# Delta-rule group pipeline: the cumulative-gate rows are broadcast earlier and kept in SBUF, and the Gram, decay and output-gain stages are moved between steps and PSUM tensors

A Trainium2 kernel in raw Bass, reviewed for correctness before it was run.

## The reference

~~~python
import jax, jax.numpy as jnp
from jax import lax
import numpy as np
D_MODEL = 2048
BATCH = 1
SEQ = 256
DEPTH = 1
PLE_DIM = 256
EPS = 1e-6
GM_CHUNK = 128
GM_GROUP_DIM = 128
GM_GROUPS = D_MODEL // 256
GM_WIDTH = GM_GROUPS * GM_GROUP_DIM
DN_HEAD_DIM = 128
DN_HEADS = D_MODEL // DN_HEAD_DIM
DN_WIDTH = DN_HEADS * DN_HEAD_DIM
DN_CONV = 4
DN_CHUNK = 64
D_FF = ((-(-(8 * D_MODEL) // 3) + 255) // 256) * 256
IN_SIZES = (2 * GM_WIDTH, 3 * DN_WIDTH, DN_WIDTH, DN_HEADS, DN_HEADS, 2 * D_MODEL)
IN_WIDTH = sum(IN_SIZES)
IN_SPLIT_POINTS = tuple(int(c) for c in np.cumsum(IN_SIZES)[:-1])
kernel_name = "hybrid_gmlp_gated_deltanet_block"
def rms_norm(x, gain):
    xf = x.astype(jnp.float32)
    xf = xf * lax.rsqrt(jnp.mean(xf * xf, axis=-1, keepdims=True) + EPS)
    return (xf * gain.astype(jnp.float32)).astype(x.dtype)
def l2norm(x):
    return x * lax.rsqrt(jnp.sum(x * x, axis=-1, keepdims=True) + EPS)
def chunked_spatial_gating(uv, v_gain, w_s, b_s):
    b, s, _ = uv.shape
    u, v = jnp.split(uv, 2, axis=-1)
    v = rms_norm(v, v_gain)
    v = v.reshape(b, s // GM_CHUNK, GM_CHUNK, GM_GROUPS, GM_GROUP_DIM)
    causal = jnp.tril(jnp.ones((GM_CHUNK, GM_CHUNK), dtype=bool))
    w = jnp.where(causal[None], w_s, 0.0)
    sv = jnp.einsum('gts,bnsgc->bntgc', w, v) + jnp.transpose(b_s)[None, None, :, :, None]
    return u * sv.reshape(b, s, GM_WIDTH)
def causal_short_conv(x, w):
    c = x.shape[-1]
    y = lax.conv_general_dilated(
        x, w[:, None, :].astype(x.dtype), window_strides=(1,),
        padding=((DN_CONV - 1, 0),), dimension_numbers=('NWC', 'WIO', 'NWC'),
        feature_group_count=c)
    return jax.nn.silu(y)
def gated_delta_rule(q, k, v, g, beta):
    out_dtype = v.dtype
    f32 = jnp.float32
    b, s, h, dk = q.shape
    dv = v.shape[-1]
    n = s // DN_CHUNK
    q = l2norm(q.astype(f32)) * (dk ** -0.5)
    k = l2norm(k.astype(f32))
    v = v.astype(f32)
    def chunks(t):
        t = t.reshape((b, n, DN_CHUNK, h) + t.shape[3:])
        return jnp.moveaxis(t, 3, 1)
    q, k, v = chunks(q), chunks(k), chunks(v)
    g = jnp.cumsum(chunks(g.astype(f32)), axis=-1)
    beta = chunks(beta.astype(f32))
    tril = jnp.tril(jnp.ones((DN_CHUNK, DN_CHUNK), dtype=bool))
    strict = jnp.tril(jnp.ones((DN_CHUNK, DN_CHUNK), dtype=bool), -1)
    diff = g[..., :, None] - g[..., None, :]
    decay = jnp.where(tril, jnp.exp(jnp.where(tril, diff, 0.0)), 0.0)
    k_beta = k * beta[..., None]
    m = jnp.where(strict, jnp.einsum('bhnid,bhnjd->bhnij', k_beta, k) * decay, 0.0)
    rhs = jnp.concatenate([v * beta[..., None], k_beta * jnp.exp(g)[..., None]], axis=-1)
    sol = lax.linalg.triangular_solve(m, rhs, left_side=True, lower=True, unit_diagonal=True)
    u_c, w_c = sol[..., :dv], sol[..., dv:]
    qk = jnp.einsum('bhnid,bhnjd->bhnij', q, k) * decay
    g_last = g[..., -1]
    q_dec = q * jnp.exp(g)[..., None]
    k_tail = k * jnp.exp(g_last[..., None] - g)[..., None]
    def step(state, xs):
        qk_i, u_i, w_i, qd_i, kt_i, gl_i = xs
        v_new = u_i - jnp.einsum('bhcd,bhde->bhce', w_i, state)
        o = jnp.einsum('bhcd,bhde->bhce', qd_i, state) + jnp.einsum('bhij,bhje->bhie', qk_i, v_new)
        state = state * jnp.exp(gl_i)[..., None, None] + jnp.einsum('bhcd,bhce->bhde', kt_i, v_new)
        return state, o
    xs = tuple(jnp.moveaxis(t, 2, 0) for t in (qk, u_c, w_c, q_dec, k_tail, g_last))
    state0 = jnp.zeros((b, h, dk, dv), f32)
    _, o = lax.scan(step, state0, xs)
    o = jnp.transpose(o, (1, 0, 3, 2, 4)).reshape(b, s, h, dv)
    return o.astype(out_dtype)
def setup_inputs(seed: int = 0) -> dict:
    key = jax.random.key(seed)
    ks = jax.random.split(key, 24)
    f32 = jnp.float32
    def normal(k, shape, scale):
        return jax.random.normal(k, shape, f32) * scale
    def gain(k, shape):
        return 1.0 + 0.02 * jax.random.normal(k, shape, f32)
    L = DEPTH
    x = jax.random.normal(ks[0], (BATCH, SEQ, D_MODEL), f32)
    p = jax.random.normal(ks[1], (DEPTH, BATCH, SEQ, PLE_DIM), f32)
    norm_mix = gain(ks[2], (L, D_MODEL))
    w_in = normal(ks[3], (L, D_MODEL, IN_WIDTH), D_MODEL ** -0.5)
    gm_v_norm = gain(ks[4], (L, GM_WIDTH))
    gm_w_s = normal(ks[5], (L, GM_GROUPS, GM_CHUNK, GM_CHUNK), GM_CHUNK ** -0.5)
    gm_b_s = 1.0 + 0.1 * jax.random.normal(ks[6], (L, GM_GROUPS, GM_CHUNK), f32)
    dn_conv_w = normal(ks[7], (L, DN_CONV, 3 * DN_WIDTH), DN_CONV ** -0.5)
    dn_a_log = jnp.log(jax.random.uniform(ks[8], (L, DN_HEADS), f32, 1.0, 16.0))
    dt = jnp.exp(jax.random.uniform(ks[9], (L, DN_HEADS), f32, np.log(1e-3), np.log(1e-1)))
    dn_dt_bias = dt + jnp.log(-jnp.expm1(-dt))
    dn_out_norm = gain(ks[10], (L, DN_HEAD_DIM))
    w_branch_a = normal(ks[11], (L, GM_WIDTH, D_MODEL), GM_WIDTH ** -0.5)
    w_branch_b = normal(ks[12], (L, DN_WIDTH, D_MODEL), DN_WIDTH ** -0.5)
    w_out = normal(ks[13], (L, D_MODEL, D_MODEL), D_MODEL ** -0.5)
    norm_ffn = gain(ks[14], (L, D_MODEL))
    w_gate_up = normal(ks[15], (L, D_MODEL, 2 * D_FF), D_MODEL ** -0.5)
    w_down = normal(ks[16], (L, D_FF, D_MODEL), D_FF ** -0.5)
    ple_norm = gain(ks[17], (L, D_MODEL))
    w_ple_gate = normal(ks[18], (L, D_MODEL, D_MODEL), D_MODEL ** -0.5)
    w_ple_proj = normal(ks[19], (L, PLE_DIM, D_MODEL), PLE_DIM ** -0.5)
    norm_final = gain(ks[20], (D_MODEL,))
    return {"x": x, "p": p, "norm_mix": norm_mix, "w_in": w_in, "gm_v_norm": gm_v_norm,
            "gm_w_s": gm_w_s, "gm_b_s": gm_b_s, "dn_conv_w": dn_conv_w, "dn_a_log": dn_a_log,
            "dn_dt_bias": dn_dt_bias, "dn_out_norm": dn_out_norm, "w_branch_a": w_branch_a,
            "w_branch_b": w_branch_b, "w_out": w_out, "norm_ffn": norm_ffn, "w_gate_up": w_gate_up,
            "w_down": w_down, "ple_norm": ple_norm, "w_ple_gate": w_ple_gate,
            "w_ple_proj": w_ple_proj, "norm_final": norm_final}
def reference(x, p, norm_mix, w_in, gm_v_norm, gm_w_s, gm_b_s, dn_conv_w, dn_a_log, dn_dt_bias,
              dn_out_norm, w_branch_a, w_branch_b, w_out, norm_ffn, w_gate_up, w_down,
              ple_norm, w_ple_gate, w_ple_proj, norm_final):
    b, s, _ = x.shape
    for i in range(DEPTH):
        h = rms_norm(x, norm_mix[i])
        proj = h @ w_in[i]
        gm_uv, dn_qkv, dn_z, dn_beta, dn_a, gate_logits = jnp.split(proj, IN_SPLIT_POINTS, axis=-1)
        y_a = chunked_spatial_gating(jax.nn.gelu(gm_uv, approximate=False), gm_v_norm[i], gm_w_s[i], gm_b_s[i])
        qkv = causal_short_conv(dn_qkv, dn_conv_w[i])
        q, k, v = jnp.split(qkv, 3, axis=-1)
        q = q.reshape(b, s, DN_HEADS, DN_HEAD_DIM)
        k = k.reshape(b, s, DN_HEADS, DN_HEAD_DIM)
        v = v.reshape(b, s, DN_HEADS, DN_HEAD_DIM)
        beta = jax.nn.sigmoid(dn_beta)
        g = -jnp.exp(dn_a_log[i].astype(jnp.float32)) * jax.nn.softplus(
            dn_a.astype(jnp.float32) + dn_dt_bias[i].astype(jnp.float32))
        o = gated_delta_rule(q, k, v, g, beta)
        o = rms_norm(o, dn_out_norm[i]) * jax.nn.silu(dn_z.reshape(b, s, DN_HEADS, DN_HEAD_DIM))
        y_b = o.reshape(b, s, DN_WIDTH)
        gate_a, gate_b = jnp.split(jax.nn.sigmoid(gate_logits), 2, axis=-1)
        merged = gate_a * (y_a @ w_branch_a[i]) + gate_b * (y_b @ w_branch_b[i])
        x = x + merged @ w_out[i]
        h = rms_norm(x, norm_ffn[i])
        f_gate, f_up = jnp.split(h @ w_gate_up[i], 2, axis=-1)
        x = x + (jax.nn.silu(f_gate) * f_up) @ w_down[i]
        ple_gate = jax.nn.sigmoid(rms_norm(x, ple_norm[i]) @ w_ple_gate[i])
        x = x + ple_gate * (p[i] @ w_ple_proj[i])
    return rms_norm(x, norm_final)
_drawn_inputs = setup_inputs
def setup_inputs(seed=0):
    import zlib
    import numpy as np
    out = dict(_drawn_inputs(seed))
    spreads = {}
    factors = {'norm_mix': 3.931,
     'gm_v_norm': 34.712,
     'dn_out_norm': 38.169,
     'norm_ffn': 13.637,
     'ple_norm': 200.0,
     'norm_final': 23.832,
     'gm_b_s': 4.299,
     'w_ple_gate': 21.872,
     'p': 8.0,
     'w_ple_proj': 8.0}
    for name, (base, spread) in spreads.items():
        noise = np.random.default_rng([zlib.crc32(name.encode()), seed]).standard_normal(out[name].shape)
        drawn = base * np.exp(spread * noise) if base else spread * noise
        out[name] = __import__('jax').numpy.asarray(drawn.astype(out[name].dtype))
    for name, factor in factors.items():
        out[name] = (out[name] * factor).astype(out[name].dtype)
    return out
~~~

## The kernel before

This version passed the check below.

Parts that the change does not touch are left out, as marked.

~~~python
import numpy as np
import concourse.bass as bass
from concourse import mybir
F32 = mybir.dt.float32
F32R = mybir.dt.float32r
ACT = mybir.ActivationFunctionType
ALU = mybir.AluOpType
ds = bass.ds
P = 128
SEQ = 256
D = 2048
TILES = SEQ // P
KD = D // P
HEADS = 16
GROUP = 4
NGROUPS = HEADS // GROUP
GM = 1024
GMT = GM // P
FF = 5632
KF = FF // P
PLE = 256
COLS = 512
HALF_K = 2
RING = 4
LEAD = 3
EPS = 1e-6
BIG = 1e30
HID = D // P // HALF_K
HGM = GM // P // HALF_K
HFF = KF // HALF_K
NB = D // COLS
FB = FF // COLS
BLK_U, BLK_V, BLK_Q, BLK_K, BLK_DV, BLK_Z, BLK_GA, BLK_GB = 0, 2, 4, 8, 12, 16, 20, 24
C_MIX, C_FFN, C_PLE, C_FIN, C_GMV, C_DNO, C_CONV = 0, 16, 32, 48, 64, 72, 73
NCOL = C_CONV + 4 * 48
PLAN = [("qkv", 4, 3 * HID, (2, 1)), ("uv", 1, 4 * HID, (2, 2)), ("z", 2, 2 * HID, (1, 1)),
# ... lines 37 to 44 left out
TOTAL = _h
# ... lines 46 to 50 left out
def build(nc, win, wba, wa, wb, wo, wgu, wd, wpg, wpp, xT_d, pT_d, cols_d, hv_d, gmw_d, gmb_d, out_d):
    scratch_m = nc.dram_tensor("inv_in", (8, 4, 32, 32), F32, kind="Internal").ap()
    scratch_x = nc.dram_tensor("inv_out", (8, 4, 8, 4, 32), F32, kind="Internal").ap()
# ... lines 54 to 60 left out
    def sem(name):
        return nc.alloc_semaphore(name)
# ... lines 63 to 73 left out
    conv = [shared(f"conv_{c}", [P, GROUP, SEQ], F32, 16 + 4 * n) for n, c in enumerate("qkv")]
    kn = shared("kn", [P, GROUP, SEQ], F32, 32)
    vbeta = shared("vbeta", [P, 8, P], F32, 36)
    kbeg = shared("kbeg", [P, GROUP, P], F32, 40)
    ktail = shared("ktail", [P, GROUP, P], F32, 42)
    qdec = shared("qdec", [P, GROUP, P], F32, 44)
    negm = shared("negm", [P, 8, P], F32, 46)
    qkT = shared("qkT", [P, 8, P], F32, 50)
    inv = shared("inv", [P, 8, P], F32, 54)
    invT = shared("invT", [P, 8, P], F32, 58)
# ... lines 84 to 88 left out
    diagT = shared("diagT", [P, 8, 32], F32, 70)
    diag = shared("diag", [P, 8, 32], F32, 73)
    vnew = shared("vnew", [P, 8, P], F32, 74)
    p32 = shared("p32", [P, 8, 32], F32, 78)
    p64 = shared("p64", [64, 8, 64], F32, 79)
    nwT = shared("nwT", [P, GROUP, P], F32, 81)
    state = shared("state", [P, GROUP, P], F32, 83)
    vg = shared("vg", [P, TILES, GM], F32, 16)
    uT = shared("uT", [P, GMT, SEQ], F32, 28)
    gmw = shared("gmw", [P, GMT, P], F32, 62)
    gmb = shared("gmb", [P, GMT, P], F32, 66)
    ytmp = shared("ytmp", [P, GMT, SEQ], F32, 16)
    wba_sb = shared("wba_sb", [P, KD, 48], F32, 62)
    g1 = shared("g1", [48, SEQ], F32, 71)
    g2 = shared("g2", [48, SEQ], F32, 72)
    praw = shared("praw", [P, PLE // P, SEQ], F32, 70)
    mask_m = shared("mask_m", [P, P], F32, 85)
    mask_q = shared("mask_q", [P, P], F32, 85.5)
    bg = shared("bg", [80, SEQ], F32, 86)
    ident = shared("ident", [P, P], F32, 87)
# ... lines 109 to 119 left out
    R = at("R", [P, SEQ], F32)
# ... lines 121 to 134 left out
    acc = [nc.alloc_psum_tensor(f"acc{n}", [P, 2, COLS], F32) for n in range(2)]
    ps = [nc.alloc_psum_tensor(f"ps{n}", [P, 2, COLS], F32) for n in range(2)]
# ... lines 137 to 140 left out
    psv = [heads(x, SEQ) for x in psf]
    psq = [heads(x, P) for x in psf]
    raw_in = [sem(f"raw_in{n}") for n in range(RING)]
    hi_done, lo_done, half_used = sem("hi_done"), sem("lo_done"), sem("half_used")
# ... lines 145 to 154 left out
    convv_silu = sem("convv_silu")
    qk_sq, sel_done, g_out = sem("qk_sq"), sem("sel_done"), sem("g_out")
    qk_len, qk_mean, k_inv, k_rooted, k_diag_done, k_rows_out = (sem("qk_len"), sem("qk_mean"), sem("k_inv"), sem("k_rooted"),
                                                                 sem("k_diag_done"), sem("k_rows_out"))
    k_normed, diff_done, decay_done, qdec_done = sem("k_normed"), sem("diff_done"), sem("decay_done"), sem("qdec_done")
    gram_m_out, gram_q_out, negm_done, qkT_done = sem("gram_m_out"), sem("gram_q_out"), sem("negm_done"), sem("qkT_done")
    kT_out, vT_out, k_scaled, v_scaled = sem("kT_out"), sem("vT_out"), sem("k_scaled"), sem("v_scaled")
    m_stored, m_in, x_inv, x_stored, invT_placed, inv_zero = (sem("m_stored"), sem("m_in"), sem("x_inv"), sem("x_stored"),
                                                           sem("invT_placed"), sem("inv_zero"))
    merge_out, merge_act, merge_dve = sem("merge_out"), sem("merge_act"), sem("merge_dve")
    delta_out, delta_act, delta_dve = sem("delta_out"), sem("delta_act"), sem("delta_dve")
    o_len, o_mean, o_root, o_diag, o_rows, ps_free = (sem("o_len"), sem("o_mean"), sem("o_root"), sem("o_diag"), sem("o_rows"),
                                                      sem("ps_free"))
    o_gained, diagT_in, eye_made, diag_turned = sem("o_gained"), sem("diagT_in"), sem("eye_made"), sem("diag_turned")
    gm_masked, v_gelu, v_mean, v_root, v_normed = sem("gm_masked"), sem("v_gelu"), sem("v_mean"), sem("v_root"), sem("v_normed")
    u_scaled, u_gelu, sv_out, sv_biased, ya_dve, ya_hi, ya_lo = (sem("u_scaled"), sem("u_gelu"), sem("sv_out"), sem("sv_biased"),
                                                               sem("ya_dve"), sem("ya_hi"), sem("ya_lo"))
    z_scaled, z_silu, z_gated, yb_hi, yb_lo = sem("z_scaled"), sem("z_silu"), sem("z_gated"), sem("yb_hi"), sem("yb_lo")
    gate_scaled, gate_sig, mix_prod, mix_hi, mix_lo = sem("gate_scaled"), sem("gate_sig"), sem("mix_prod"), sem("mix_hi"), sem("mix_lo")
# ... lines 174 to 180 left out
    def load_half(sp, src, row, h, n):
        if not (isinstance(h, int) and h < RING):
            sp.wait_ge(lo_done, h - RING + 1)
        sp.dma_start(raw[:, n % RING], src[ds(row, P), :].rearrange("p (k n) -> p k n", k=HALF_K)).then_inc(raw_in[n % RING], 16)
    def split_hi(act, phase, i, n):
# ... lines 186 to 189 left out
        if not (isinstance(h, int) and h < RING):
            act.wait_ge(half_used, h - RING + 1)
        nc.scalar.activation(whi[:, s], raw[:, s], ACT.Copy).then_inc(hi_done, 1)
    def split_lo(dve, phase, i, n):
        h, s = half_of(phase, i, n + LEAD), (n + LEAD) % RING
# ... lines 195 to 198 left out
    def use_half(pe, phase, i, n, buf, first, last, kt0, xhi, xlo, rows=False):
        s = n % RING
        pe.wait_ge(lo_done, half_of(phase, i, n) + 1)
        for kt in range(HALF_K):
# ... lines 203 to 211 left out
            else:
                for m in range(4):
# ... lines 214 to 217 left out
                    mm = nc.tensor.matmul(o, wl, xhi[:, k], start=False, stop=end, skip_group_check=True)
        mm.then_inc(half_used, 1)
    def acc_free(pe, phase, i, buf, n):
        u = use_of(phase, i, buf, n)
# ... lines 222 to 235 left out
    with nc.Block() as block:
# ... lines 237 to 291 left out
        def _(pool):
# ... lines 293 to 323 left out
            INV_STEPS = 63
# ... lines 325 to 344 left out
            v0 += NGROUPS * INV_STEPS
            pool.wait_ge(x_stored, 64 * NGROUPS)
            pool.dma_start(gmw[:], gmw_d).then_inc(gm_in, 16)
            pool.dma_start(gmb[:].rearrange("p g n -> p (g n)"), gmb_d.to_broadcast([P, GM])).then_inc(gm_in, 16)
            pool.wait_ge(merge_out, 4 * NGROUPS - 3)
            pool.wait_ge(diag_turned, NGROUPS)
            pool.dma_start(praw[:], pT_d).then_inc(p_in, 16)
            pool.wait_ge(gm_in, 32)
# ... lines 353 to 393 left out
        def _(pe):
# ... lines 395 to 425 left out
            def x_part(c):
                return lambda: pe.wait_ge(x0_lo, c + 1)
            x_part(0)()
            def tok_tile(ap, h, m):
                return ap[:, h, m * P:(m + 1) * P]
            def columns(src, n, signal):
                for h in range(GROUP):
                    for m in range(TILES):
                        c = 8 * n + 2 * h + m
                        last = mm(psf[0][:, c:c + 1], tok_tile(src, h, m), ones[:, 0:1], start=True, stop=True)
                last.then_inc(signal, 1)
            def rows(src, signal):
                for b in range(2):
                    last = mm(ps[0][:, b], ones[:], piece(src, b).rearrange("p h n -> p (h n)"), start=True, stop=True)
                last.then_inc(signal, 1)
            def k_columns(g):
                pe.wait_ge(qk_sq, 2 * g + 1)
                columns(t[1], 1, qk_len)
            def k_rows(g):
                pe.wait_ge(k_diag_done, g + 1)
                rows(t[1], k_rows_out)
            def q_columns(g):
                pe.wait_ge(qk_sq, 2 * g + 2)
                pe.wait_ge(negm_done, g + 1)
                columns(t[0], 0, qk_len)
            def grams(g):
                pe.wait_ge(ps_free, g + 1)
                pe.wait_ge(sel_done, g + 1)
                for h in range(GROUP):
                    last = mm(psv[1][:, h], selg[32:48, h:h + 1].to_broadcast([16, P]), bg[32:48, :], start=True, stop=True)
                last.then_inc(g_out, 1)
                pe.wait_ge(k_normed, g + 1)
                for m in range(TILES):
                    for h in range(GROUP):
                        last = mm(psq[0][:, 4 * m + h], tok_tile(kn, h, m), tok_tile(kn, h, m), start=True, stop=True)
                last.then_inc(gram_m_out, 1)
            def transpose_k(g):
                pe.wait_ge(diff_done, 2 * g + 2)
                for m in range(TILES):
                    for h in range(GROUP):
                        last = nc.tensor.transpose(psq[1][:, 4 * m + h], tok_tile(kn, h, m), ident[:])
                last.then_inc(kT_out, 1)
            def gram_q(g):
                pe.wait_ge(conv_silu, 2 * g + 2)
                pe.wait_ge(k_scaled, 2 * g + 2)
                for m in range(TILES):
                    for h in range(GROUP):
                        last = mm(psq[1][:, 4 * m + h], tok_tile(kn, h, m), tok_tile(conv[0], h, m), start=True, stop=True)
                last.then_inc(gram_q_out, 1)
            def q_gram_columns(g):
                gram_q(g)
                q_columns(g)
            def transpose_v(d):
                pe.wait_ge(convv_silu, d + 1)
                pe.wait_ge(qkT_done, d + 1)
                for m in range(TILES):
                    for h in range(GROUP):
                        last = nc.tensor.transpose(psq[1][:, 4 * m + h], tok_tile(conv[2], h, m), ident[:])
                last.then_inc(vT_out, 1)
            PAIRS = ((0, 32), (64, 96))
            def merge32_a(d):
                pe.wait_ge(diagT_in, 16 * (d + 1))
                pe.wait_ge(qk_mean, 2 * d + 2)
                carry_wait(pe)
                for a, (top, low) in enumerate(PAIRS):
                    for x in range(8):
                        last = mm(ps[0][top:top + 32, a, 32 * x:32 * x + 32], negm[low:low + 32, x, top:top + 32],
                                  diagT[low:low + 32, x], start=True, stop=True)
                last.then_inc(merge_out, 1)
            def merge32_b(d):
# ... lines 496 to 499 left out
                for a, (top, low) in enumerate(PAIRS):
                    for x in range(8):
                        last = mm(ps[1][top:top + 32, a, 32 * x:32 * x + 32], diag[top:top + 32, x],
                                  p32[top:top + 32, x], start=True, stop=True)
                for x in range(8):
                    last = mm(ps[1][32:64, 0, 256 + 32 * x:288 + 32 * x], p32[0:32, x], diag[0:32, x], start=True, stop=True)
# ... lines 506 to 520 left out
            def first_tile(d):
                pe.wait_ge(merge_dve, 4 * d + 4)
                for h in range(GROUP):
                    last = mm(psq[1][:, h], invT[:, h], vbeta[:, h], start=True, stop=True)
                last.then_inc(delta_out, 1)
                for h in range(GROUP):
                    last = mm(psq[1][:, 4 + h], kbeg[:, h], invT[:, 4 + h], start=True, stop=True)
                last.then_inc(delta_out, 1)
            def carry(d):
                pe.wait_ge(delta_act, 3 * d + 1)
                for h in range(GROUP):
                    last = mm(psq[0][:, h], ktail[:, h], vnew[:, h], start=True, stop=True)
                last.then_inc(delta_out, 1)
            def second_tile(d):
                pe.wait_ge(delta_dve, 2 * d + 2)
                for h in range(GROUP):
                    mm(psq[0][:, 4 + h], invT[:, 4 + h], vbeta[:, 4 + h], start=True, stop=False)
                    last = mm(psq[0][:, 4 + h], nwT[:, h], state[:, h], start=False, stop=True)
                last.then_inc(delta_out, 1)
            def outputs(d):
                pe.wait_ge(delta_act, 3 * d + 2)
                pe.wait_ge(qdec_done, d + 1)
                for h in range(GROUP):
                    mm(psv[1][:, h, 0:P], vnew[:, h], qkT[:, h], start=True, stop=True)
                    mm(psv[1][:, h, P:SEQ], vnew[:, 4 + h], qkT[:, 4 + h], start=True, stop=False)
                    last = mm(psv[1][:, h, P:SEQ], state[:, h], qdec[:, h], start=False, stop=True)
                last.then_inc(delta_out, 1)
            def o_columns(d, g=None):
                pe.wait_ge(delta_act, 3 * d + 3)
                if g is not None:
                    pe.wait_ge(k_normed, g + 1)
                columns(t[2], 2, o_len)
            def o_row(d):
                pe.wait_ge(o_diag, d + 1)
                rows(t[2], o_rows)
            FINISH = {3: transpose_v, 5: merge32_a, 6: merge32_b, 7: merge64_a, 8: merge64_b, 9: first_tile, 10: carry,
                      11: second_tile, 12: outputs}
            START = {15: grams, 18: transpose_k, 22: q_gram_columns}
            def stages(d, g, n0):
                steps = {}
                def put(n, f, *a):
                    if n0 <= n < n0 + HID:
                        steps.setdefault(n - n0, []).append(lambda: f(*a))
                if d is not None:
                    for n, f in FINISH.items():
                        put(n, f, d)
                    put(13, o_columns, d, g)
                    put(14, o_row, d)
                if g is not None:
                    put(11, k_columns, g)
                    put(12, k_rows, g)
                    for n, f in START.items():
                        put(n, f, g)
                return steps
            def group(g, d, extra=({}, {}), last=({}, {})):
                for p, buf, use in ((0, 0, 0), (1, 1, 0), (2, 0, 1)):
                    after = {n: (lambda fs: lambda: [f() for f in fs])(fs) for n, fs in stages(d, g, p * HID).items()}
                    if p < 2:
                        after.update(extra[p])
                        for n, f in last[p].items():
                            after[n] = (lambda a, b: lambda: (a(), b()))(after[n], f) if n in after else f
                    gemm("qkv", g, p * HID, HID, buf, use, ahi, alo, after=after)
            group(0, None, extra=({1: x_part(1), 3: x_part(2), 5: lambda: (x_part(3)(), first_sum()), 6: beta_a},
                                  {}), last=({}, {4: tok_columns}))
            with pe.Fori(1, NGROUPS) as g:
                group(g, g - 1)
            def spatial():
                pe.wait_ge(v_normed, TILES)
                pe.wait_ge(gm_masked, 1)
                pe.wait_ge(ps_free, NGROUPS + 1)
                for x in range(GMT):
                    for m in range(TILES):
                        last = mm(psv[x // 4][:, x % 4, m * P:(m + 1) * P], vg[:, m, x * P:(x + 1) * P], gmw[:, x], start=True, stop=True)
                last.then_inc(sv_out, 1)
            for p, buf in ((0, 0), (1, 1)):
# ... lines 596 to 609 left out
            def operand_ready(done, last):
                return lambda: pe.wait_ge(done, last)
            pe.wait_ge(mix_lo, 6)
            gemm("out", 0, 0, HID, 0, 0, mhi, mlo, after={5: operand_ready(mix_lo, 8)})
# ... lines 614 to 651 left out
        def _(act):
# ... lines 653 to 659 left out
            def x_hi(c):
                act.wait_ge(x0_gain, c + 1)
                f(ahi[:, 4 * c:4 * c + 4], t[2 * (c % 2)][:], ACT.Copy).then_inc(x0_hi, 1)
            def x_square(q):
                act.wait_ge(x_in[q // 2], 16)
# ... lines 665 to 674 left out
            def silu_qk(c, p, g):
# ... lines 676 to 678 left out
                f(t[c][:], conv[c][:], ACT.Square).then_inc(qk_sq, 1)
            def silu_k(g):
                silu_qk(1, 0, g)
            def silu_q(g):
                silu_qk(0, 1, g)
            def k_root(d):
                act.wait_ge(k_inv, d + 1)
                f(length[:, 1], length[:, 1], ACT.Sqrt).then_inc(k_rooted, 1)
            def g_exp(d):
                act.wait_ge(g_out, d + 1)
                f(vnew[:, 4:8], psv[1][:, :, P:SEQ], ACT.Exp).then_inc(decay_done, 1)
            def decay_m(d):
                act.wait_ge(diff_done, 2 * d + 1)
                f(negm[:], negm[:], ACT.Exp, scale=-1.0).then_inc(decay_done, 1)
            def decay_q(d):
                act.wait_ge(diff_done, 2 * d + 2)
                f(qkT[:], qkT[:], ACT.Exp).then_inc(decay_done, 1)
            def silu_v(d):
                act.wait_ge(conv_done, 12 * d + 12)
                f(conv[2][:], conv[2][:], ACT.Silu).then_inc(convv_silu, 1)
            def copy_p32(d):
                act.wait_ge(merge_out, 4 * d + 1)
                for a, top in enumerate((0, 64)):
                    f(p32[top:top + 32], heads(ps[0][top:top + 32, a, 0:256], 32), ACT.Copy).then_inc(merge_act, 1)
                act.wait_ge(diag_turned, d + 1)
                for a in range(2):
                    part = slice(32 * a, 32 * a + 32)
                    f(inv[part, :, part], diag[part], ACT.Copy).then_inc(merge_act, 1)
            def copy_inv(d):
                act.wait_ge(merge_out, 4 * d + 2)
                f(inv[32:64, :, 0:32], heads(ps[1][32:64, 0, 256:512], 32), ACT.Copy).then_inc(merge_act, 1)
            def copy_v0(d):
                act.wait_ge(delta_out, 5 * d + 1)
                f(vnew[:, 0:4], psq[1][:, 0:4], ACT.Copy).then_inc(delta_act, 1)
            def copy_v1(d):
                act.wait_ge(delta_out, 5 * d + 4)
                f(vnew[:, 4:8], psq[0][:, 4:8], ACT.Copy).then_inc(delta_act, 1)
            def square_o(d):
                act.wait_ge(delta_out, 5 * d + 5)
                f(t[2][:], psv[1], ACT.Square).then_inc(delta_act, 1)
            def o_rt(d):
                act.wait_ge(o_mean, 2 * d + 2)
                f(length[:, 2], length[:, 2], ACT.Sqrt).then_inc(o_root, 1)
            def store_m(g):
                act.wait_ge(negm_done, g + 1)
                carry_wait(act)
                for a in range(4):
                    act.dma_start(scratch_m[:, a].rearrange("x i j -> i x j"),
                                  negm[32 * a:32 * a + 32, :, 32 * a:32 * a + 32]).then_inc(m_stored, 16)
            def load_m(g):
                act.wait_ge(m_stored, 64 * (g + 1))
                carry_wait(act)
# ... lines 731 to 736 left out
                for q in range(4):
                    act.dma_start(scratch_x[:, :, :, q].rearrange("x a c i -> (x a) c i"),
                                  blk_xT[32 * q:32 * q + 32]).then_inc(x_stored, 16)
            def load_diag(d):
                act.wait_ge(x_stored, 64 * (d + 1))
                carry_wait(act)
                act.dma_start(diagT[:], scratch_x.rearrange("x a c q i -> (a c q) x i")).then_inc(diagT_in, 16)
            FINISH = {2: (silu_v,), 3: (store_x,), 4: (load_diag,), 6: (copy_p32,), 7: (copy_inv,), 10: (copy_v0,), 12: (copy_v1,),
                      13: (square_o,), 14: (o_rt,)}
            START = {10: (silu_k,), 12: (k_root,), 16: (g_exp, decay_m, decay_q), 17: (store_m,), 18: (load_m,), 21: (silu_q,)}
            def beta_g():
                act.wait_ge(ba_dve, 1)
                f(bg[0:16, :], g1[0:16, :], ACT.Sigmoid).then_inc(ba_act, 1)
                f(hv[32:48, 2:3], hv[32:48, 1:2], ACT.Exp).then_inc(ba_act, 1)
                act.wait_ge(ba_dve, 3)
                f(g2[32:48, :], g2[32:48, :], ACT.Exp, scale=-1.0).then_inc(ba_act, 1)
                act.wait_ge(ba_act, 3)
                f(g2[32:48, :], g2[32:48, :], ACT.Ln, bias=1.0).then_inc(ba_act, 1)
            def tails():
                act.wait_ge(ba_dve, 7)
                f(bg[64:80, 0:P], bg[32:48, 0:P], ACT.Exp, bias=bg[32:48, P - 1:P], scale=-1.0).then_inc(ba_act, 1)
            def tok_exp():
                act.wait_ge(tok_done, 2)
                f(tok[:, 3], tok[:, 1], ACT.Exp).then_inc(tok_eg, 1)
            for n in range(3 * HID):
                split_hi(act, "qkv", 0, n)
                if n < 3:
                    x_square(2 * n + 2)
                    x_square(2 * n + 3)
                if n == 6:
                    root(0)
                if n == 8:
                    beta_g()
                if n == 11:
                    tails()
                if n == 14:
                    tok_exp()
                for stage in START.get(n, ()):
                    stage(0)
            with act.Fori(1, NGROUPS) as g:
                for n in range(3 * HID):
                    split_hi(act, "qkv", g, n)
                    for stage in FINISH.get(n, ()):
                        stage(g - 1)
                    for stage in START.get(n, ()):
                        stage(g)
            def v_block(b):
                acc_full(act, "uv", 0, HID * (b + 1))
                if b == 0:
                    act.wait_ge(qdec_done, NGROUPS)
                    act.wait_ge(gram_q_out, NGROUPS)
                for m in range(TILES):
                    x = f(vg[:, m, COLS * b:COLS * (b + 1)], acc[b][:, m], ACT.Gelu, scale=rcol[:, m:m + 1])
                    x.then_inc(v_gelu, 1)
                    if m == TILES - 1:
                        act.wait_ge(v_gelu, 4 * b + 3)
                        act.sem_inc(acc_read[b], 1)
                    else:
                        act.wait_ge(v_gelu, 4 * b + 2 * m + 1)
                    f(t[2][:, 0:2].rearrange("p a n -> p (a n)"), vg[:, m, COLS * b:COLS * (b + 1)], ACT.Square,
                      accum_out=vsum[:, b, m:m + 1]).then_inc(v_gelu, 1)
                    act.wait_ge(v_gelu, 4 * b + 2 * m + 2)
            def u_block(b):
                act.wait_ge(ps_free, NGROUPS + 1)
                for j in range(2):
                    act.wait_ge(u_scaled, 2 * b + j + 1)
# ... lines 803 to 814 left out
            for j in range(2):
                act.wait_ge(ya_dve, j + 1)
                f(yahi[:, 4 * j:4 * j + 4], ytmp[:, 4 * j:4 * j + 4], ACT.Copy).then_inc(ya_hi, 1)
            act.wait_ge(p_in, 16)
            f(phi[:], praw[:], ACT.Copy).then_inc(p_hi, 1)
            with act.Fori(0, 2) as i:
                for b in range(2):
# ... lines 822 to 825 left out
                    for j in range(2):
                        act.wait_ge(z_gated, 4 * i + 2 * b + j + 1)
                        f(tiles(ybhi, 2 * i + b, j), piece(t[1], j), ACT.Copy).then_inc(yb_hi, 1)
            with act.Fori(0, NB) as i:
                for b in range(2):
# ... lines 831 to 835 left out
                for j in range(2):
                    act.wait_ge(mix_prod, 6 * i + 5 + j)
                    f(tiles(mhi, i, j), piece(t[2], j), ACT.Copy).then_inc(mix_hi, 1)
            def residual(n, phase, halves):
                s = res[n]
                with act.Fori(0, 2) as i:
                    for b in range(2):
# ... lines 843 to 848 left out
                        for j in range(2):
                            act.wait_ge(s["gain"], 4 * i + 2 * b + j + 1)
                            f(tiles(ahi, 2 * i + b, j), piece(t[0], j), ACT.Copy).then_inc(s["hi"], 1)
            residual(0, "out", HID)
            def ffn(i, first=False):
# ... lines 854 to 861 left out
                for j in range(2):
                    act.wait_ge(ff_prod, 2 * i + j + 1)
                    f(tiles(fhi, i, j), piece(t[2], j), ACT.Copy).then_inc(ff_hi, 1)
            ffn(0, first=True)
            with act.Fori(1, FB) as i:
# ... lines 867 to 888 left out
        def _(dve):
# ... lines 890 to 924 left out
            def convolve(c, p, g, pair):
                for tap in range(4):
                    for n in range(2):
# ... lines 928 to 933 left out
                        else:
                            dve.wait_ge(conv_mac, 36 * g + 12 * p + 6 * pair + 2 * (tap - 1) + n + 1)
                            ins = v.scalar_tensor_tensor(y, src, w, y, ALU.mult, ALU.add)
                        ins.then_inc(conv_done if tap == 3 else conv_mac, 1)
            def conv_a(c, p):
                return lambda g: convolve(c, p, g, 0)
            def conv_b(c, p):
                return lambda g: convolve(c, p, g, 1)
            def k_mean(g):
                dve.wait_ge(qk_len, 2 * g + 1)
                x = length[:, 1]
                v.tensor_scalar(x, psf[0][:, 8:16], EPS, None, ALU.add).then_inc(qk_mean, 1)
                dve.wait_ge(qk_mean, 2 * g + 1)
                v.reciprocal(x, x).then_inc(k_inv, 1)
            def q_mean(g):
                dve.wait_ge(qk_len, 2 * g + 2)
                v.tensor_scalar(length[:, 0], psf[0][:, 0:8], EPS, P * EPS, ALU.add, ALU.mult).then_inc(qk_mean, 1)
            def diagonal(c, signal):
                v.tensor_tensor(t[c][:].rearrange("p h (m n) -> p (h m) n", n=P), over(ident[:], 8), bc(length[:, c], P),
                                ALU.mult).then_inc(signal, 1)
            def k_diag(g):
                dve.wait_ge(k_rooted, g + 1)
                diagonal(1, k_diag_done)
            def norm_k(g):
                dve.wait_ge(k_rows_out, g + 1)
                v.tensor_tensor(kn[:], psv[0], conv[1][:], ALU.mult).then_inc(k_normed, 1)
            def decay_q(g):
                dve.wait_ge(conv_silu, 2 * g + 2)
                v.tensor_tensor(qdec[:], conv[0][:, :, P:SEQ], vnew[:, 4:8, :], ALU.mult).then_inc(qdec_done, 1)
            def token(k, m, h, d):
                return tok[:, k, m, ds(GROUP * d + h, 1)]
            def tokens(k, m, d):
                return bc(tok[:, k, m, ds(GROUP * d, GROUP)], P)
            def diff_m(d):
                dve.wait_ge(decay_done, 3 * d + 1)
                for m in range(TILES):
                    for h in range(GROUP):
                        x = v.scalar_tensor_tensor(negm[:, 4 * m + h], psv[1][:, h, m * P:(m + 1) * P], token(1, m, h, d), mask_m[:],
                                                   ALU.subtract, ALU.max)
                x.then_inc(diff_done, 1)
            def diff_q(d):
                for m in range(TILES):
                    for h in range(GROUP):
                        x = v.scalar_tensor_tensor(qkT[:, 4 * m + h], psv[1][:, h, m * P:(m + 1) * P], token(1, m, h, d), mask_q[:],
                                                   ALU.subtract, ALU.min)
                x.then_inc(diff_done, 1)
            def make_negm(d):
                dve.wait_ge(gram_m_out, d + 1)
                dve.wait_ge(decay_done, 3 * d + 2)
                for m in range(TILES):
                    for h in range(GROUP):
                        x = v.scalar_tensor_tensor(negm[:, 4 * m + h], psq[0][:, 4 * m + h], token(4, m, h, d), negm[:, 4 * m + h],
                                                   ALU.mult, ALU.mult)
                x.then_inc(negm_done, 1)
            def scale_v(d):
                dve.wait_ge(vT_out, d + 1)
                for m in range(TILES):
                    v.tensor_tensor(vbeta[:, 4 * m:4 * m + 4], psq[1][:, 4 * m:4 * m + 4], tokens(0, m, d), ALU.mult).then_inc(v_scaled, 1)
            def scale_k(d):
                dve.wait_ge(kT_out, d + 1)
                v.tensor_tensor(ktail[:], psq[1][:, 0:4], tokens(2, 0, d), ALU.mult).then_inc(k_scaled, 1)
                v.tensor_tensor(kbeg[:], psq[1][:, 4:8], tokens(3, 1, d), ALU.mult).then_inc(k_scaled, 1)
            def make_qkT(d):
                dve.wait_ge(gram_q_out, d + 1)
                dve.wait_ge(decay_done, 3 * d + 3)
                v.tensor_tensor(qkT[:], psq[1], qkT[:], ALU.mult).then_inc(qkT_done, 1)
            def turn_diag(d):
                dve.wait_ge(diagT_in, 16 * (d + 1))
                v.transpose(diag[:].rearrange("p x i -> p (x i)"), diagT[:].rearrange("p x i -> p (x i)")).then_inc(diag_turned, 1)
            def copy_invT32(d):
                dve.wait_ge(merge_out, 4 * d + 2)
                for a, (top, low) in enumerate(((0, 32), (64, 96))):
                    v.tensor_copy(invT[top:top + 32, :, low:low + 32], heads(ps[1][top:top + 32, a, 0:256], 32)).then_inc(merge_dve, 1)
            def copy_p64(d):
                dve.wait_ge(merge_out, 4 * d + 3)
                v.tensor_copy(p64[:], heads(ps[0][0:64, 0], 64)).then_inc(merge_dve, 1)
            def copy_invT64(d):
                dve.wait_ge(merge_out, 4 * d + 4)
                v.tensor_copy(invT[0:64, :, 64:128], heads(ps[0][0:64, 1], 64)).then_inc(merge_dve, 1)
            def copy_nwT(d):
                dve.wait_ge(delta_out, 5 * d + 2)
                v.tensor_scalar(nwT[:], psq[1][:, 4:8], -1.0, None, ALU.mult).then_inc(delta_dve, 1)
            def copy_state(d):
                dve.wait_ge(delta_out, 5 * d + 3)
                v.tensor_copy(state[:], psq[0][:, 0:4]).then_inc(delta_dve, 1)
            def o_inv(d):
                dve.wait_ge(o_len, d + 1)
                v.scalar_tensor_tensor(length[:, 2], psf[0][:, 16:24], 1.0 / P, length[:, 0], ALU.mult, ALU.add).then_inc(o_mean, 1)
                dve.wait_ge(o_mean, 2 * d + 1)
                v.reciprocal(length[:, 2], length[:, 2]).then_inc(o_mean, 1)
                dve.wait_ge(delta_act, 3 * d + 3)
                v.tensor_scalar(oT[:, ds(GROUP * d, GROUP)], psv[1], cols[:, C_DNO:C_DNO + 1], None, ALU.mult).then_inc(o_gained, 1)
            def o_diagonal(d):
                dve.wait_ge(o_root, d + 1)
                diagonal(2, o_diag)
            def norm_o(d):
                dve.wait_ge(o_gained, d + 1)
                dve.wait_ge(o_rows, d + 1)
                o = oT[:, ds(GROUP * d, GROUP)]
                v.tensor_tensor(o, o, psv[0], ALU.mult).then_inc(ps_free, 1)
            def select_heads(g):
                v.tensor_copy(selg[32:48, :], ident[32:48, ds(32 + GROUP * g, GROUP)]).then_inc(sel_done, 1)
            FINISH = {0: (make_qkT, conv_a(2, 2)), 1: (conv_b(2, 2),), 4: (scale_v,), 5: (turn_diag,), 7: (copy_invT32,), 8: (copy_p64,),
                      9: (copy_invT64,), 10: (copy_nwT,), 11: (copy_state,), 14: (o_inv, o_diagonal), 15: (norm_o,)}
            START = {11: (select_heads,), 12: (k_mean, k_diag), 13: (norm_k,), 16: (diff_m, diff_q, make_negm),
                     18: (conv_a(0, 1),), 19: (conv_b(0, 1),), 20: (scale_k,), 21: (decay_q,), 23: (q_mean,)}
            CONV_K = {8: conv_a(1, 0), 9: conv_b(1, 0)}
            def steps(n, d, g):
                if g is not None:
                    for stage in START.get(n, ()):
                        stage(g)
                if d is not None:
                    for stage in FINISH.get(n, ()):
                        stage(d)
                if g is not None and n in CONV_K:
                    CONV_K[n](g)
            def beta_a():
                dve.wait_ge(ba_out, 1)
                v.tensor_tensor(g1[:], psf[1][0:48, 0:SEQ], R[0:48, :], ALU.mult).then_inc(ba_dve, 1)
# ... lines 1053 to 1249 left out
def kernel(**inputs):
# ... lines 1251 to 1277 left out
    args = [nc.dram_tensor(f"in_{k}", x.shape, mybir.dt.from_np(x.dtype), kind="ExternalInput").ap() for k, x in arrays.items()]
    out = nc.dram_tensor("out_T", (P, KD, SEQ), F32, kind="ExternalOutput").ap()
# ... lines 1280 to 1284 left out
~~~

## The change

The change shortens the chain from the end of one head group to the start of the next. The broadcast gate rows are computed at step 1 of a trip, copied once by ScalarE into a new SBUF buffer `gb`, and read from there by the exponent and both difference stages, so `ps[1]` is released early. The k Gram matrix moves from `ps[0]` to `ps[1]`, so that it no longer waits for the previous group's output normalisation. The output gain becomes its own stage `o_gain`, and the first group keeps a separate schedule, `FIRST`.

~~~diff
--- before.py
+++ after.py
@@ -94,8 +94,9 @@
     nwT = shared("nwT", [P, GROUP, P], F32, 81)
     state = shared("state", [P, GROUP, P], F32, 83)
     vg = shared("vg", [P, TILES, GM], F32, 16)
     uT = shared("uT", [P, GMT, SEQ], F32, 28)
+    gb = shared("gb", [P, GROUP, SEQ], F32, 28)
     gmw = shared("gmw", [P, GMT, P], F32, 62)
     gmb = shared("gmb", [P, GMT, P], F32, 66)
     ytmp = shared("ytmp", [P, GMT, SEQ], F32, 16)
     wba_sb = shared("wba_sb", [P, KD, 48], F32, 62)
@@ -160,8 +161,9 @@
     gram_m_out, gram_q_out, negm_done, qkT_done = sem("gram_m_out"), sem("gram_q_out"), sem("negm_done"), sem("qkT_done")
     kT_out, vT_out, k_scaled, v_scaled = sem("kT_out"), sem("vT_out"), sem("k_scaled"), sem("v_scaled")
     m_stored, m_in, x_inv, x_stored, invT_placed, inv_zero = (sem("m_stored"), sem("m_in"), sem("x_inv"), sem("x_stored"),
                                                            sem("invT_placed"), sem("inv_zero"))
+    g_copied, exp_done = sem("g_copied"), sem("exp_done")
     merge_out, merge_act, merge_dve = sem("merge_out"), sem("merge_act"), sem("merge_dve")
     delta_out, delta_act, delta_dve = sem("delta_out"), sem("delta_act"), sem("delta_dve")
     o_len, o_mean, o_root, o_diag, o_rows, ps_free = (sem("o_len"), sem("o_mean"), sem("o_root"), sem("o_diag"), sem("o_rows"),
                                                       sem("ps_free"))
@@ -445,23 +447,32 @@
                 pe.wait_ge(k_diag_done, g + 1)
                 rows(t[1], k_rows_out)
             def q_columns(g):
                 pe.wait_ge(qk_sq, 2 * g + 2)
-                pe.wait_ge(negm_done, g + 1)
+                pe.wait_ge(ps_free, g + 1)
                 columns(t[0], 0, qk_len)
-            def grams(g):
-                pe.wait_ge(ps_free, g + 1)
+            def g_rows(g):
+                if isinstance(g, int):
+                    pe.wait_ge(ps_free, 1)
+                else:
+                    pe.wait_ge(qkT_done, g)
                 pe.wait_ge(sel_done, g + 1)
                 for h in range(GROUP):
                     last = mm(psv[1][:, h], selg[32:48, h:h + 1].to_broadcast([16, P]), bg[32:48, :], start=True, stop=True)
                 last.then_inc(g_out, 1)
+            def gram_m(g):
+                if isinstance(g, int):
+                    pe.wait_ge(g_copied, 1)
+                else:
+                    pe.wait_ge(o_gained, g)
+                    pe.wait_ge(delta_act, 3 * g)
                 pe.wait_ge(k_normed, g + 1)
                 for m in range(TILES):
                     for h in range(GROUP):
-                        last = mm(psq[0][:, 4 * m + h], tok_tile(kn, h, m), tok_tile(kn, h, m), start=True, stop=True)
+                        last = mm(psq[1][:, 4 * m + h], tok_tile(kn, h, m), tok_tile(kn, h, m), start=True, stop=True)
                 last.then_inc(gram_m_out, 1)
             def transpose_k(g):
-                pe.wait_ge(diff_done, 2 * g + 2)
+                pe.wait_ge(negm_done, g + 1)
                 for m in range(TILES):
                     for h in range(GROUP):
                         last = nc.tensor.transpose(psq[1][:, 4 * m + h], tok_tile(kn, h, m), ident[:])
                 last.then_inc(kT_out, 1)
@@ -474,11 +485,14 @@
                 last.then_inc(gram_q_out, 1)
             def q_gram_columns(g):
                 gram_q(g)
                 q_columns(g)
+            def last_rows(d):
+                return NGROUPS if isinstance(d, int) else d + 2
             def transpose_v(d):
                 pe.wait_ge(convv_silu, d + 1)
                 pe.wait_ge(qkT_done, d + 1)
+                pe.wait_ge(g_copied, last_rows(d))
                 for m in range(TILES):
                     for h in range(GROUP):
                         last = nc.tensor.transpose(psq[1][:, 4 * m + h], tok_tile(conv[2], h, m), ident[:])
                 last.then_inc(vT_out, 1)
@@ -554,9 +568,10 @@
                 pe.wait_ge(o_diag, d + 1)
                 rows(t[2], o_rows)
             FINISH = {3: transpose_v, 5: merge32_a, 6: merge32_b, 7: merge64_a, 8: merge64_b, 9: first_tile, 10: carry,
                       11: second_tile, 12: outputs}
-            START = {15: grams, 18: transpose_k, 22: q_gram_columns}
+            FIRST = {15: g_rows, 16: gram_m, 18: transpose_k, 22: q_gram_columns}
+            START = {1: g_rows, 14: gram_m, 18: transpose_k, 22: q_gram_columns}
             def stages(d, g, n0):
                 steps = {}
                 def put(n, f, *a):
                     if n0 <= n < n0 + HID:
@@ -568,9 +583,9 @@
                     put(14, o_row, d)
                 if g is not None:
                     put(11, k_columns, g)
                     put(12, k_rows, g)
-                    for n, f in START.items():
+                    for n, f in (FIRST if isinstance(g, int) else START).items():
                         put(n, f, g)
                 return steps
             def group(g, d, extra=({}, {}), last=({}, {})):
                 for p, buf, use in ((0, 0, 0), (1, 1, 0), (2, 0, 1)):
@@ -684,10 +699,13 @@
             def k_root(d):
                 act.wait_ge(k_inv, d + 1)
                 f(length[:, 1], length[:, 1], ACT.Sqrt).then_inc(k_rooted, 1)
             def g_exp(d):
+                act.wait_ge(g_copied, d + 1)
+                f(vnew[:, 4:8], gb[:, :, P:SEQ], ACT.Exp).then_inc(exp_done, 1)
+            def g_copy(d):
                 act.wait_ge(g_out, d + 1)
-                f(vnew[:, 4:8], psv[1][:, :, P:SEQ], ACT.Exp).then_inc(decay_done, 1)
+                f(gb[:], psv[1], ACT.Copy).then_inc(g_copied, 1)
             def decay_m(d):
                 act.wait_ge(diff_done, 2 * d + 1)
                 f(negm[:], negm[:], ACT.Exp, scale=-1.0).then_inc(decay_done, 1)
             def decay_q(d):
@@ -742,9 +760,10 @@
                 carry_wait(act)
                 act.dma_start(diagT[:], scratch_x.rearrange("x a c q i -> (a c q) x i")).then_inc(diagT_in, 16)
             FINISH = {2: (silu_v,), 3: (store_x,), 4: (load_diag,), 6: (copy_p32,), 7: (copy_inv,), 10: (copy_v0,), 12: (copy_v1,),
                       13: (square_o,), 14: (o_rt,)}
-            START = {10: (silu_k,), 12: (k_root,), 16: (g_exp, decay_m, decay_q), 17: (store_m,), 18: (load_m,), 21: (silu_q,)}
+            FIRST = {10: (silu_k,), 12: (k_root,), 15: (g_copy,), 16: (decay_m,), 17: (store_m, g_exp, decay_q), 18: (load_m,), 21: (silu_q,)}
+            START = {2: (g_copy,), 10: (silu_k,), 11: (decay_m,), 12: (k_root,), 15: (store_m,), 16: (load_m, g_exp, decay_q), 21: (silu_q,)}
             def beta_g():
                 act.wait_ge(ba_dve, 1)
                 f(bg[0:16, :], g1[0:16, :], ACT.Sigmoid).then_inc(ba_act, 1)
                 f(hv[32:48, 2:3], hv[32:48, 1:2], ACT.Exp).then_inc(ba_act, 1)
@@ -770,9 +789,9 @@
                 if n == 11:
                     tails()
                 if n == 14:
                     tok_exp()
-                for stage in START.get(n, ()):
+                for stage in FIRST.get(n, ()):
                     stage(0)
             with act.Fori(1, NGROUPS) as g:
                 for n in range(3 * HID):
                     split_hi(act, "qkv", g, n)
@@ -958,32 +977,33 @@
                 dve.wait_ge(k_rows_out, g + 1)
                 v.tensor_tensor(kn[:], psv[0], conv[1][:], ALU.mult).then_inc(k_normed, 1)
             def decay_q(g):
                 dve.wait_ge(conv_silu, 2 * g + 2)
+                dve.wait_ge(exp_done, g + 1)
                 v.tensor_tensor(qdec[:], conv[0][:, :, P:SEQ], vnew[:, 4:8, :], ALU.mult).then_inc(qdec_done, 1)
             def token(k, m, h, d):
                 return tok[:, k, m, ds(GROUP * d + h, 1)]
             def tokens(k, m, d):
                 return bc(tok[:, k, m, ds(GROUP * d, GROUP)], P)
             def diff_m(d):
-                dve.wait_ge(decay_done, 3 * d + 1)
+                dve.wait_ge(g_copied, d + 1)
                 for m in range(TILES):
                     for h in range(GROUP):
-                        x = v.scalar_tensor_tensor(negm[:, 4 * m + h], psv[1][:, h, m * P:(m + 1) * P], token(1, m, h, d), mask_m[:],
+                        x = v.scalar_tensor_tensor(negm[:, 4 * m + h], gb[:, h, m * P:(m + 1) * P], token(1, m, h, d), mask_m[:],
                                                    ALU.subtract, ALU.max)
                 x.then_inc(diff_done, 1)
             def diff_q(d):
                 for m in range(TILES):
                     for h in range(GROUP):
-                        x = v.scalar_tensor_tensor(qkT[:, 4 * m + h], psv[1][:, h, m * P:(m + 1) * P], token(1, m, h, d), mask_q[:],
+                        x = v.scalar_tensor_tensor(qkT[:, 4 * m + h], gb[:, h, m * P:(m + 1) * P], token(1, m, h, d), mask_q[:],
                                                    ALU.subtract, ALU.min)
                 x.then_inc(diff_done, 1)
             def make_negm(d):
                 dve.wait_ge(gram_m_out, d + 1)
-                dve.wait_ge(decay_done, 3 * d + 2)
+                dve.wait_ge(decay_done, 2 * d + 1)
                 for m in range(TILES):
                     for h in range(GROUP):
-                        x = v.scalar_tensor_tensor(negm[:, 4 * m + h], psq[0][:, 4 * m + h], token(4, m, h, d), negm[:, 4 * m + h],
+                        x = v.scalar_tensor_tensor(negm[:, 4 * m + h], psq[1][:, 4 * m + h], token(4, m, h, d), negm[:, 4 * m + h],
                                                    ALU.mult, ALU.mult)
                 x.then_inc(negm_done, 1)
             def scale_v(d):
                 dve.wait_ge(vT_out, d + 1)
@@ -994,9 +1014,9 @@
                 v.tensor_tensor(ktail[:], psq[1][:, 0:4], tokens(2, 0, d), ALU.mult).then_inc(k_scaled, 1)
                 v.tensor_tensor(kbeg[:], psq[1][:, 4:8], tokens(3, 1, d), ALU.mult).then_inc(k_scaled, 1)
             def make_qkT(d):
                 dve.wait_ge(gram_q_out, d + 1)
-                dve.wait_ge(decay_done, 3 * d + 3)
+                dve.wait_ge(decay_done, 2 * d + 2)
                 v.tensor_tensor(qkT[:], psq[1], qkT[:], ALU.mult).then_inc(qkT_done, 1)
             def turn_diag(d):
                 dve.wait_ge(diagT_in, 16 * (d + 1))
                 v.transpose(diag[:].rearrange("p x i -> p (x i)"), diagT[:].rearrange("p x i -> p (x i)")).then_inc(diag_turned, 1)
@@ -1020,9 +1040,10 @@
                 dve.wait_ge(o_len, d + 1)
                 v.scalar_tensor_tensor(length[:, 2], psf[0][:, 16:24], 1.0 / P, length[:, 0], ALU.mult, ALU.add).then_inc(o_mean, 1)
                 dve.wait_ge(o_mean, 2 * d + 1)
                 v.reciprocal(length[:, 2], length[:, 2]).then_inc(o_mean, 1)
-                dve.wait_ge(delta_act, 3 * d + 3)
+            def o_gain(d):
+                dve.wait_ge(delta_out, 5 * d + 5)
                 v.tensor_scalar(oT[:, ds(GROUP * d, GROUP)], psv[1], cols[:, C_DNO:C_DNO + 1], None, ALU.mult).then_inc(o_gained, 1)
             def o_diagonal(d):
                 dve.wait_ge(o_root, d + 1)
                 diagonal(2, o_diag)
@@ -1033,15 +1054,17 @@
                 v.tensor_tensor(o, o, psv[0], ALU.mult).then_inc(ps_free, 1)
             def select_heads(g):
                 v.tensor_copy(selg[32:48, :], ident[32:48, ds(32 + GROUP * g, GROUP)]).then_inc(sel_done, 1)
             FINISH = {0: (make_qkT, conv_a(2, 2)), 1: (conv_b(2, 2),), 4: (scale_v,), 5: (turn_diag,), 7: (copy_invT32,), 8: (copy_p64,),
-                      9: (copy_invT64,), 10: (copy_nwT,), 11: (copy_state,), 14: (o_inv, o_diagonal), 15: (norm_o,)}
-            START = {11: (select_heads,), 12: (k_mean, k_diag), 13: (norm_k,), 16: (diff_m, diff_q, make_negm),
+                      9: (copy_invT64,), 10: (copy_nwT,), 11: (copy_state,), 13: (o_gain,), 14: (o_inv, o_diagonal), 15: (norm_o,)}
+            FIRST = {11: (select_heads,), 12: (k_mean, k_diag), 13: (norm_k,), 16: (diff_m, make_negm), 17: (diff_q,),
+                     18: (conv_a(0, 1),), 19: (conv_b(0, 1),), 20: (scale_k,), 21: (decay_q,), 23: (q_mean,)}
+            START = {0: (select_heads,), 10: (diff_m,), 12: (k_mean, k_diag), 13: (norm_k,), 15: (make_negm,), 16: (diff_q,),
                      18: (conv_a(0, 1),), 19: (conv_b(0, 1),), 20: (scale_k,), 21: (decay_q,), 23: (q_mean,)}
             CONV_K = {8: conv_a(1, 0), 9: conv_b(1, 0)}
             def steps(n, d, g):
                 if g is not None:
-                    for stage in START.get(n, ()):
+                    for stage in (FIRST if isinstance(g, int) else START).get(n, ()):
                         stage(g)
                 if d is not None:
                     for stage in FINISH.get(n, ()):
                         stage(d)
~~~

## The check

The check is the build for the chip, then a run in the instruction-level simulator with its race detector on. The run must end, and the outputs must be finite and agree with the reference within bounds. The ways it can end:

A. it passes
B. a data race: two accesses to the same memory (SBUF, PSUM or DRAM) that nothing orders, a PSUM bank conflict among them
C. a semaphore race: a wait that different increments can meet, or an increment or clear that is not ordered with a wait and can change what the wait sees
D. deadlock or hang: instructions wait on each other for ever, whether the build finds the cycle, the simulator stops, or the run times out
E. NaN or inf turns up in an output or on the way
F. wrong values: finite, but they differ from the reference by more than the check allows
G. a read of memory that was never written or still holds another tile's data, or an access out of bounds
H. the build refuses the kernel: no space, an operand or instruction that the hardware rules do not allow, or a check of the builder such as low-precision accumulation
I. the chip stops the program with an error

## The review, before the run

Notation: in the loop d = g-1. `ps[1]` is seen as `psv[1]` and `psq[1]`, two banks on all partitions.

**`ps[1]`, in trip order**
- `make_qkT(d)` reads it. `g_rows(g)` waits `qkT_done >= g`, which is that read. Safe.
- `g_copy(g)` reads it. `transpose_v(d)` waits `g_copied >= d + 2`, which is g+1. The tail passes the int d = 3 and waits for 4, the final count. Safe.
- `outputs(d)` writes `psv[1]` and raises `delta_out` to 5d+5. Two engines then read both banks in full:
  - ScalarE runs `square_o`, which waits `delta_out, 5 * d + 5`.
  - VectorE runs `o_gain`, which now waits `delta_out, 5 * d + 5`.
- Nothing orders these two reads. The old code put `dve.wait_ge(delta_act, 3 * d + 3)` before the gain, and it also came after `o_len`, which PE issues only after `square_o`. Both orderings are gone.
- The Trainium skill's page "PSUM — Partial Sum Buffer" says that two engines on one bank and quadrant at once collide, two reads included.
- In the loop `norm_k(g)` precedes `o_gain(d)` on VectorE and may separate them in time. In the tail g is None, so both engines can wake on `delta_out >= 20` and read the same banks together.
- `gram_m(g)` waits `o_gained >= g` and `delta_act >= 3 * g`, so the next write is safe against both readers. It does not order the readers with each other.
- `transpose_k` waits `negm_done`, after `make_negm` reads `psq[1]`. Safe.

The old code appears to have kept such pairs apart. `diff_m` waited for `g_exp` although its data needed only `g_out`. `copy_v0` and `copy_nwT` use different banks. `copy_inv` and `copy_invT32` share a bank but use different quadrants.

**`ps[0]`**
- `q_columns(g)` now waits `ps_free >= g + 1`, which is `norm_o(g-1)`, the last reader. For g = 0, `gram_m(0)` has already made PE wait for `k_normed`. Safe.
- `o_columns` waits `k_normed` and `o_row` waits `o_diag`. Unchanged.

**`gb` (28–32 KiB)**
- It overlaps only `uT` among the visible buffers; `conv` ends at 28 and `kn` starts at 32.
- `g_copy(g)` overwrites it after ScalarE has waited `diff_done >= 2g` in `decay_q(g-1)`, so `diff_q(g-1)` is finished.
- `g_exp` waits `g_copied` on its own engine. All 4×256 columns are written before any read.

**`negm`, written six steps earlier**
- `diff_m(g)` runs at VectorE step 10. At step 9 `copy_invT64(d)` waited `merge_out >= 4d+4`, so every merge that reads the old `negm` is complete.
- The store DMA completes before the inversion, which precedes the merges.

**`qkT`, `vnew`, `selg`**
- `diff_q(g)` follows `o_gain(d)`, so `outputs(d)` has finished reading `qkT`.
- `g_exp(g)` follows `square_o(d)` on ScalarE, so the old `vnew[:, 4:8]` has been read. `decay_q` on VectorE waits `exp_done >= g+1`.
- `select_heads(g)` at step 0 follows `diff_m(g-1)`, which waited `g_copied` and therefore the earlier `g_rows`.

**Counts**
- `decay_done` gains 2 per group; its waits are 2d+1 and 2d+2.
- `diff_done` gains 2 and keeps its order in both tables.
- `exp_done` and `g_copied` gain 1 each, ending at 4. `delta_out` gains 5.

**Deadlock**
- Loop chain: DVE 0 → PE 1 → ACT 2 → PE 3. Later, PE 12 → ACT/DVE 13 → PE 13 → DVE/ACT 14 → PE 14 → DVE 15 → ACT 15.
- `FIRST` chain: PE 15 → ACT 15 → DVE `diff_m` 16 → ACT `decay_m` 16; together with PE `gram_m` 16, that releases `make_negm`.
- Every wait lies within the three-half lead, and ScalarE issues its split before its stages. No cycle found.

**Numerics**
The copy is fp32 and the formulas are unchanged. Operand shapes and partition starts match.

The place that deserves the least trust is `o_gain` beside `square_o`. The remaining doubt is whether the detector reports two unordered reads of one PSUM bank; data values alone would be right.

Chances: A 0.38, B 0.52, C 0.02, D 0.03, E 0.01, F 0.02, G 0.01, H 0.01, I 0.00.

Forecast: B.

## The result

The version failed with a data race.

~~~text
PsumBankConflict: PSUM bank conflict (core 0): DVE READ(ps1) and the earlier Activation READ(ps1) both use PSUM bank 6, partitions 0-31, and nothing orders them: the earlier instruction is Activation instruction #96 and engine DVE is only synchronized with Activation instructions through #95. Two engines may not access one 2048-byte PSUM bank within the same 32-partition quadrant at the same time, reads included and whether or not their bytes overlap (here partitions 0-127 on Activation and 0-127 on DVE): the bank is one single-ported RAM per partition and the hardware does not arbitrate. On trn2 the NEFF runs to completion and NRT reports TRAINIUM_NC_ERROR_TYPE_PSUM_COLLISION (NRT_EXEC_COMPLETED_WITH_ERR, code 1004), a colliding read can return corrupted data and a colliding Activation or DVE write is mostly dropped; measured for every pairing of a PE write, an Activation read or write and a DVE read or write in one block, clean across quadrants and across banks. Order the two with a semaphore wait, or put them on different banks. (neuron-cc's scheduler fences such pairs, in a pass concourse does not run; Tile serializes the accesses to each PSUM bank.)
Prior Instruction I-11431 : ACT Activation wait:S[delta_out]>=R[Activation_tmp_11428] out=[dt.float32@t2_117_set:[[1024, 128], [1, 1024]]] in=[dt.float32@ps1_set:[[1024, 128], [1, 1024]], 0, 1, 0] func=ActivationFunctionType.Square  update:S[delta_act]++1
Current Instruction I-13619 : DVE TensorScalarPtr out=[dt.float32@oT_55_set:R[DVE_tmp_13617][[4096, 128], [1, 1024]]] in=[dt.float32@ps1_set:[[1024, 128], [1, 1024]], dt.float32@cols_103_set+72:[[265, 128], [1, 1]]] op0=AluOpType.mult reverse0=False op1=AluOpType.bypass reverse1=False apply_transpose=False is_tensor_scalar_addr=False is_scalar_tensor_tensor=False is_tensor_tensor_scan=False negate_second_output=False  update:S[o_gained]++1
~~~

## The repair

A later version passed the same check. Against the failing version:

~~~diff
--- before.py
+++ after.py
@@ -1036,19 +1036,19 @@
             def copy_state(d):
                 dve.wait_ge(delta_out, 5 * d + 3)
                 v.tensor_copy(state[:], psq[0][:, 0:4]).then_inc(delta_dve, 1)
             def o_inv(d):
                 dve.wait_ge(o_len, d + 1)
                 v.scalar_tensor_tensor(length[:, 2], psf[0][:, 16:24], 1.0 / P, length[:, 0], ALU.mult, ALU.add).then_inc(o_mean, 1)
                 dve.wait_ge(o_mean, 2 * d + 1)
                 v.reciprocal(length[:, 2], length[:, 2]).then_inc(o_mean, 1)
             def o_gain(d):
-                dve.wait_ge(delta_out, 5 * d + 5)
+                dve.wait_ge(delta_act, 3 * d + 3)
                 v.tensor_scalar(oT[:, ds(GROUP * d, GROUP)], psv[1], cols[:, C_DNO:C_DNO + 1], None, ALU.mult).then_inc(o_gained, 1)
             def o_diagonal(d):
                 dve.wait_ge(o_root, d + 1)
                 diagonal(2, o_diag)
             def norm_o(d):
                 dve.wait_ge(o_gained, d + 1)
                 dve.wait_ge(o_rows, d + 1)
                 o = oT[:, ds(GROUP * d, GROUP)]
                 v.tensor_tensor(o, o, psv[0], ALU.mult).then_inc(ps_free, 1)
~~~

## Why

**The fault.** After the change, two engines read both banks of `ps[1]` in full, and no wait orders one read after the other.

- ScalarE, `square_o(d)`: `act.wait_ge(delta_out, 5 * d + 5)`, then `f(t[2][:], psv[1], ACT.Square).then_inc(delta_act, 1)`.
- VectorE, `o_gain(d)`: `dve.wait_ge(delta_out, 5 * d + 5)`, then `v.tensor_scalar(oT[:, ds(GROUP * d, GROUP)], psv[1], ...)`.

**The arithmetic.** `delta_out` rises five times per group: twice in `first_tile`, then once each in `carry`, `second_tile` and `outputs`. So 5d+5 means that `outputs(d)` has written `psv[1]`. That is enough for the data each reader needs. It lets both readers start, and orders neither behind the other.

`delta_act` rises three times per group: `copy_v0`, `copy_v1`, `square_o`. So 3d+3 means that `square_o(d)` has completed.

**What the old code had.** The gain stood inside `o_inv` behind `dve.wait_ge(delta_act, 3 * d + 3)`. It was ordered a second time by `dve.wait_ge(o_len, d + 1)`, because PE raises `o_len` only after `o_columns` has waited for the same `delta_act` value. Moving the gain to step 13, ahead of `o_inv` at step 14, lost the second ordering. The new semaphore lost the first.

In the loop, `norm_k(g)` runs on VectorE just before `o_gain(d)` and waits for `k_rows_out`. PE issues `k_rows` after `outputs` at step 12. For these two reads, that wait therefore also says that `outputs` is done, and nothing about `square_o`.

**The message.** The four PSUM tensors of two banks each fill the eight banks. In allocation order `ps1` takes banks 6 and 7, so bank 6 is its first half. Both printed access patterns are 128 partitions by 1024 elements. The earlier instruction is the `Square` that updates `delta_act`; the current one is the multiply that updates `o_gained`. VectorE is ordered only after ScalarE instruction #95, and the `Square` is #96.

The `Square` waits on a register value and the `oT` destination has a register offset. That fits the group loop rather than the tail, where d is a Python integer. The message does not name the trip.

**The repair.** One line changes: `o_gain` waits `dve.wait_ge(delta_act, 3 * d + 3)`. The increment sits on the `Square` itself, so VectorE reads only after that instruction has completed. The data dependency stays covered, because `square_o(d)` has already waited for 5d+5. This cures the fault: the two reads become ordered, in the loop and in the tail alike, since both use the same function.

It adds no cycle among the lines shown. The one semaphore wait in `square_o(d)` is for `outputs(d)`, whose own waits are for earlier ScalarE copies and `qdec_done`, not for `o_gain(d)`. The later version passed the same check.

**What has nothing to do with it.** The buffer `gb`, the move of the Gram matrix to `psq[1]`, the `decay_done` counts and the `FIRST` tables are all unchanged in the passing version. In `gram_m`, `pe.wait_ge(delta_act, 3 * g)` and `pe.wait_ge(o_gained, g)` hold the next PE write behind both readers, but do not order the readers with each other.

**Not settled.** The message does not name ScalarE instruction #95; by the loop's code it is the `split_hi` copy at step 13, issued just before `square_o`. The evidence does not show whether the tail, with d = 3, would have been reported on its own; that is not run.

## On a chip

Yes, if the two reads overlap in time: the Trainium skill's page "PSUM — Partial Sum Buffer" reports a ScalarE read with a VectorE read on one bank and quadrant raising the collision error in 20 of 20 executes, with status 1004 and mostly wrong data for the readers. Here that could corrupt `oT` or the squares in `t[2]` that feed the output normalisation. Whether this kernel's timing makes them overlap on a chip is not run.

## The review in hindsight

The review named both the letter and the pair. The deciding step was to compare what each reader of `psv[1]` waits for after the move, and to see that "Nothing orders these two reads". It also traced both lost orderings, the `delta_act` wait and the path through `o_len`.

One emphasis could mislead, although the sentence itself holds. It wrote that in the loop `norm_k(g)` "may separate them in time" and leaned on the tail. The instructions reported have register operands, which points to the loop. Separation in time is not an ordering, and this stage does not supply one: `norm_k` waits for `k_rows_out`, which PE can raise without `square_o` having finished.

It also left 0.38 on a pass, with the doubt "whether the detector reports two unordered reads of one PSUM bank". The skill page it cited counts reads against reads as a collision, and the old code's `delta_act` wait, needed by no data dependency, was a second sign that such pairs had to be ordered.

## What to carry to other kernels

When a PSUM reader is moved earlier or given a different semaphore, list every other engine's access to the same bank and quadrant, reads included, and find the wait that orders each pair. A wait for the common producer alone orders neither reader behind the other; one has to come after the other's completion, or the two have to use different banks or quadrants. A wait that looks stronger than the data needs may be the one that keeps two engines off a bank.
